# A change to a kernel

A Trainium2 kernel in Tile for eight cores. Each change is traced through the code before it is run; then its result is given, and at the end why.

## The inputs

From the reference program:

~~~python
D_MODEL = 1024
BATCH = 1
SEQ = 256
DEPTH = 2
CHUNK = 64
CONV_CH = 512
CONV_K = 31
RET_HEADS = 4
RET_DK = 64
RET_DV = 128
RET_QK_W = RET_HEADS * RET_DK
RET_V_W = RET_HEADS * RET_DV
MIX_W = CONV_CH + RET_V_W
IN_W = 2 * CONV_CH + 2 * RET_QK_W + 2 * RET_V_W
ROPE_BASE = 10000.0
D_FF = 3584
N_EXPERTS = 8
TOP_K = 2
MOE_BLOCK = 256
N_DENSE = (DEPTH + 1) // 2
N_MOE = DEPTH // 2
ALPHA = (2.0 * DEPTH) ** 0.25
BETA = (8.0 * DEPTH) ** -0.25
LN_EPS = 1e-5
kernel_name = 'hybrid_conv_retention_moe_block'
_drawn_inputs = setup_float32
def setup_float32(seed: int = 0) -> dict:
    key = jax.random.key(0)
    ks = jax.random.split(key, 20)
    def nrm(k, shape, scale):
        return jax.random.normal(k, shape, jnp.float32) * scale
    return {
        'x': nrm(ks[0], (BATCH, SEQ, D_MODEL), 1.0),
        'w_in': nrm(ks[1], (DEPTH, D_MODEL, IN_W), D_MODEL ** -0.5),
        'w_out': nrm(ks[2], (DEPTH, MIX_W, D_MODEL), BETA * MIX_W ** -0.5),
        'conv_w': nrm(ks[3], (DEPTH, CONV_K, CONV_CH), CONV_K ** -0.5),
        'conv_b': nrm(ks[4], (DEPTH, CONV_CH), 0.02),
        'conv_ln_g': 1.0 + nrm(ks[5], (DEPTH, CONV_CH), 0.02),
        'conv_ln_b': nrm(ks[6], (DEPTH, CONV_CH), 0.02),
        'ret_gn_g': 1.0 + nrm(ks[7], (DEPTH, RET_V_W), 0.02),
        'ln1_g': 1.0 + nrm(ks[8], (DEPTH, D_MODEL), 0.02),
        'ln1_b': nrm(ks[9], (DEPTH, D_MODEL), 0.02),
        'ln2_g': 1.0 + nrm(ks[10], (DEPTH, D_MODEL), 0.02),
        'ln2_b': nrm(ks[11], (DEPTH, D_MODEL), 0.02),
        'dense_w1': nrm(ks[12], (N_DENSE, D_MODEL, D_FF), D_MODEL ** -0.5),
        'dense_w3': nrm(ks[13], (N_DENSE, D_MODEL, D_FF), D_MODEL ** -0.5),
        'dense_w2': nrm(ks[14], (N_DENSE, D_FF, D_MODEL), BETA * D_FF ** -0.5),
        'moe_router': nrm(ks[15], (N_MOE, D_MODEL, N_EXPERTS), D_MODEL ** -0.5),
        'moe_w1': nrm(ks[16], (N_MOE, N_EXPERTS, D_MODEL, D_FF), D_MODEL ** -0.5),
        'moe_w3': nrm(ks[17], (N_MOE, N_EXPERTS, D_MODEL, D_FF), D_MODEL ** -0.5),
        'moe_w2': nrm(ks[18], (N_MOE, N_EXPERTS, D_FF, D_MODEL), BETA * D_FF ** -0.5),
    }
def setup_float32(seed=0):
    import zlib
    import numpy as np
    out = dict(_drawn_inputs(seed))
    spreads = {}
    factors = {'conv_b': 3.884, 'conv_ln_g': 4.613, 'conv_ln_b': 5.503, 'ret_gn_g': 6.316}
    for name, (base, spread) in spreads.items():
        noise = np.random.default_rng([zlib.crc32(name.encode()), seed]).standard_normal(out[name].shape)
        drawn = base * np.exp(spread * noise) if base else spread * noise
        out[name] = __import__('jax').numpy.asarray(drawn.astype(out[name].dtype))
    for name, factor in factors.items():
        out[name] = (out[name] * factor).astype(out[name].dtype)
    return out
def setup_inputs():
    return {k: jnp.asarray(v).astype(jnp.bfloat16) for k, v in setup_float32(0).items()}
~~~

## The kernel

This version passes the check below. Parts that the changes do not touch are left out, as marked.

~~~python
import numpy as np
import ml_dtypes
import concourse.bass as bass
from concourse import mybir
BF = mybir.dt.bfloat16
F32 = mybir.dt.float32
I32 = mybir.dt.int32
ACT = mybir.ActivationFunctionType
# ... lines 9 to 14 stand in the diff
FH = 1792
NF = 14
CAP = 256
BIG = 1000.0
def input_shard_spec():
    return {
# ... lines 21 to 24 left out
        "dense_w1": (None, None, A8),
        "dense_w3": (None, None, A8),
        "dense_w2": (None, A8, None),
        "moe_w1": (None, ("core_a", "core_b"), None, "hbm"),
        "moe_w3": (None, ("core_a", "core_b"), None, "hbm"),
        "moe_w2": (None, ("core_a", "core_b"), "hbm", None),
    }
def _tables():
# ... lines 33 to 53 left out
    lc[64:, 64:] = 1.0 / 128
    tri = (p[:, None] < p[None, :]).astype(np.float64)
    ones = np.ones((128, 128))
    sel4 = np.zeros((128, 128))
# ... lines 58 to 64 stand in the diff
def kernel(tc, ins, outs):
    nc = tc.nc
    out = outs[0]
    pid = nc.partition_id()
# ... lines 69 to 71 left out
    cb_d = nc.inline_tensor(cb_np, name="cst_bf")
    cf_d = nc.inline_tensor(cf_np, name="cst_fp")
    x = ins["x"]
    from contextlib import ExitStack
    with ExitStack() as es:
        cst = es.enter_context(tc.sbuf_pool(name="cst", bufs=1))
        big = es.enter_context(tc.sbuf_pool(name="big", bufs=1))
        wk = es.enter_context(tc.sbuf_pool(name="wk", bufs=1))
# ... lines 80 to 101 stand in the diff
        OFF_WO = OFF_A
        OFF_D1 = OFF_WO + 24576
        OFF_D3 = OFF_D1 + 7168
        OFF_D2 = OFF_D3 + 7168
# ... lines 106 to 118 stand in the diff
        VB = cst.tile([128, 2, 4], BF, name="VB")
        nc.gpsimd.memset(VB[:], 0.0)
        BT = cst.tile([128, 2, 8], BF, name="BT")
        nc.gpsimd.memset(BT[:], 0.0)
        with nc.allow_non_contiguous_dma(reason="small per-channel vectors"):
            cw = ins["conv_w"]
# ... lines 125 to 129 left out
            for two in range(2):
                nc.gpsimd.dma_start(out=VB[two * 64:two * 64 + 64, :, 0:1], in_=ins["conv_b"].rearrange("l (c o) -> c l o", o=1))
            nc.gpsimd.dma_start(out=VB[0:64, :, 1:2], in_=ins["conv_ln_g"].rearrange("l (c o) -> c l o", o=1))
            nc.gpsimd.dma_start(out=VB[64:128, :, 1:2], in_=ins["ret_gn_g"].rearrange("l (c o) -> c l o", o=1))
            for l in range(2):
                nc.gpsimd.dma_start(out=BT[0:64, l, :], in_=ins["conv_ln_b"][l].rearrange("(r p) -> p r", p=64))
        LNV = wk.tile([4, 4, 2, 256], BF, name="LNV", tag="k4", bufs=3)
        for i, n in enumerate(("ln1_g", "ln1_b", "ln2_g", "ln2_b")):
            nc.scalar.dma_start(out=LNV[:, i], in_=ins[n].rearrange("l (q f) -> q l f", q=4))
        xr = wk.tile([128, 256], BF, name="xr", tag="hk", bufs=6)
        xs = x[0, bass.ds(pid * 32, 32), :]
        for q in range(4):
            nc.scalar.dma_start(out=xr[q * 32:(q + 1) * 32, :], in_=xs[:, q * 256:(q + 1) * 256])
        def load_wout(l):
# ... lines 144 to 161 stand in the diff
        for e in range(2):
            for w, nm in enumerate(("moe_w1", "moe_w3")):
                tiles = []
                for c in range(2):
# ... lines 166 to 183 stand in the diff
        MHALF = cst.tile([128, 1], F32, name="MHALF")
        nc.gpsimd.memset(MHALF[:], -0.5)
        EPST = cst.tile([128, 1], F32, name="EPST")
        nc.gpsimd.memset(EPST[:], EPS)
        VF = cst.tile([128, 2, 4], F32, name="VF")
        nc.gpsimd.tensor_copy(out=VF[:], in_=VB[:])
        for l in range(2):
            nc.gpsimd.tensor_copy(out=SBs[l][0:64, :, 1, :],
                                  in_=VB[0:64, l, 1:2].unsqueeze(2).to_broadcast([64, 8, 32]))
        def swap_qk(l, eng):
            W = WIN[l]
            for half in range(2):
                dst = W[:, :, 256:384].rearrange("p k (a h f) -> p k a h f", a=2, h=2)[:, :, :, half, :]
                srcv = W[:, :, 128:256].rearrange("p k (a h f) -> p k a h f", a=2, h=2)[:, :, :, 1 - half, :]
                eng.tensor_copy(out=dst, in_=srcv)
        def make_dg(l):
            D = cst.tile([128, 16, 64], BF, name=f"DG{l}", tag="DG")
            nc.gpsimd.tensor_tensor(out=D[:], in0=IDD.unsqueeze(1).to_broadcast([128, 16, 64]),
                                    in1=WT[:, l, :].unsqueeze(2).to_broadcast([128, 16, 64]), op=ALU.mult)
            return D
        DG = [make_dg(0), None]
        swap_qk(0, nc.vector)
        swap_qk(1, nc.gpsimd)
        XT0 = wk.tile([128, 8, 256], BF, name="XT0", tag="k4", bufs=3)
        for a in range(2):
            p_ = pt((128, 8, 128), BF)
            for k in range(8):
# ... lines 211 to 245 stand in the diff
                nc.tensor.transpose(p_[:, j, :], hb[:, j * 128:(j + 1) * 128], IDENT)
            hts = wk.tile([128, 256], BF, tag="hk", name="hts", bufs=6)
            nc.vector.tensor_copy(out=hts[:], in_=p_[:].rearrange("p j c -> p (j c)"))
            HT = wk.tile([128, 8, 2, 4, 32], BF, tag="k4", name=name, bufs=3)
            exchange(HT[:].rearrange("p r j q t -> p r (j q t)"), hts[:], repeat="R p f -> S p R f")
            return lambda k: HT[:, :, k % 2, k // 2, :]
        res = wk.tile([128, 256], F32, name="res0", tag="hres", bufs=2)
        nc.vector.tensor_copy(out=res[:], in_=xr[:])
        def mixer(l, rhs_of, res):
            W = WIN[l]
            SB = SBs[l]
# ... lines 257 to 270 stand in the diff
            nc.vector.tensor_tensor(out=m2[:], in0=pqs[:, 0:256], in1=CS[:, 256:512], op=ALU.mult)
            Q = wk.tile([64, 256], BF, tag="hk", name="Q", bufs=6)
# ... lines 273 to 312 stand in the diff
            z, A = Z[:, :, 0, :], Z[:, :, 1, :]
            zq = wk.tile([128, 8, 32], BF, tag="hk", name="zq", bufs=6)
            nc.vector.tensor_tensor(out=zq[:], in0=z, in1=z, op=ALU.mult)
            pst = pt((128, 2, 4, 32))
            for w, src in ((0, z), (1, zq[:])):
                for R in range(8):
                    nc.tensor.matmul(pst[0:64, w], LC[:, 0:64], src[:, R, :].unsqueeze(1).to_broadcast([128, 4, 32]),
                                     start=(R == 0), stop=(R == 7), skip_group_check=True)
                for h in range(4):
                    for r2 in range(2):
                        nc.tensor.matmul(pst[64:128, w, h, :], LC[:, 64:128], src[:, 2 * h + r2, :],
                                         start=(r2 == 0), stop=(r2 == 1), skip_group_check=True)
            msq = wk.tile([128, 128], F32, tag="hk", name="msq", bufs=6)
            mean = pst[:, 0].rearrange("p h t -> p (h t)")
            e2 = pst[:, 1].rearrange("p h t -> p (h t)")
            nc.scalar.activation(out=msq[:], in_=mean, func=ACT.Square)
            zc = wk.tile([128, 4, 2, 32], F32, tag="w1", name="zc", bufs=4)
            nc.vector.tensor_tensor(out=zc[:], in0=z.rearrange("p (h two) t -> p h two t", two=2),
# ... lines 331 to 371 stand in the diff
            M = 128 if m < 3 else 64
            pa = pt((128, 2, 256))
            for w, D in ((0, D1), (1, D3)):
                for k in range(8):
                    nc.tensor.matmul(pa[0:M, w, :], D[:, k, m * 128:m * 128 + M], rhs1(k), start=(k == 0), stop=(k == 7),
                                     skip_group_check=True)
# ... lines 378 to 384 stand in the diff
                k = k2 * 2 + kk
                for m in range(4):
                    M = 128 if m < 3 else 64
# ... lines 388 to 408 stand in the diff
            off = OFF_D1 if e == 0 else OFF_W13
            for f in range(7):
                T = big.tile([128, 2, 1024], BF, name=f"w2_{e}{f}", offset=off)
# ... lines 412 to 420 stand in the diff
            for q in range(4):
                tot += cc.remote_dma_broadcast_einops(H[:, :, q, :], hb3[q * 32:(q + 1) * 32, :], remote_sem=cc.sems[0],
                                                      repeat="R (a b) f -> S (R b) a f", sizes={"a": 2})
            cc.wait_inc(cc.sems[0], tot, acquire=[H[:]])
        IDF = wk.tile([128, 128], F32, name="IDF", tag="hk", bufs=6)
        nc.gpsimd.tensor_copy(out=IDF[:], in_=IDENT)
        RF = wk.tile([128, 8, 8], F32, name="RF")
        nc.gpsimd.tensor_copy(out=RF[:], in_=RT[:])
        p_ = pt((128, 2, 128))
        for j in range(2):
            nc.tensor.transpose(p_[:, j, :], h3[:, j * 128:(j + 1) * 128], IDF[:])
        h3T = wk.tile([128, 2, 128], F32, name="h3T", tag="w1", bufs=4)
        nc.scalar.copy(out=h3T[:], in_=p_[:])
        plg = pt()
# ... lines 435 to 442 left out
        nc.vector.tensor_scalar(out=bs[:], in0=M8[:, 0:1], scalar1=M8[:, 1:2], scalar2=-0.5, op0=ALU.add, op1=ALU.mult)
# ... lines 444 to 449 left out
        for d in range(2):
            nc.vector.scalar_tensor_tensor(out=GS[:, :, d, :], in0=v4(tg), scalar=1.0, in1=v4(mk), op0=ALU.add, op1=ALU.mult)
        GT = wk.tile([128, 2, 2], F32, name="GT")
        exchange(GT[:], GS[:].rearrange("p j d e -> p (j d e)"), rearrange="R (a b) (S e) -> S (R b) a e", sizes={"a": 2, "S": 8})
        mb = wk.tile([128, 2, 2], BF, name="mb")
        nc.vector.tensor_scalar(out=mb[:], in0=GT[:], scalar1=0.0, scalar2=None, op0=ALU.is_gt)
        pp = pt()
        nc.tensor.matmul(pp[:, 0:4], TRI, mb[:].rearrange("p a e -> p (a e)"), start=True, stop=False, skip_group_check=True)
        nc.tensor.matmul(pp[:, 2:4], ONES, mb[:, 0, :], start=False, stop=True, skip_group_check=True)
        nc.tensor.matmul(pp[:, 8:10], ONES, mb[:, 0, :], start=True, stop=False, skip_group_check=True)
        nc.tensor.matmul(pp[:, 8:10], ONES, mb[:, 1, :], start=False, stop=True, skip_group_check=True)
        pos = wk.tile([128, 2, 2], F32, name="pos")
        nc.vector.scalar_tensor_tensor(out=pos[:].rearrange("p a e -> p (a e)"), in0=mb[:].rearrange("p a e -> p (a e)"),
                                       scalar=-BIG, in1=pp[:, 0:4], op0=ALU.mult, op1=ALU.add)
        CN = wk.tile([128, 4], F32, name="CN")
        nc.vector.tensor_scalar(out=CN[:, 0:2], in0=pp[:, 8:10], scalar1=8.0, scalar2=256.0, op0=ALU.max, op1=ALU.min)
        nc.vector.tensor_scalar(out=CN[:, 2:4], in0=pp[:, 8:10], scalar1=128.0, scalar2=255.0, op0=ALU.is_gt, op1=ALU.mult)
# ... lines 467 to 472 stand in the diff
            for a in range(2):
                nc.vector.tensor_scalar(out=S[e][:, a, :], in0=IOTA, scalar1=pos[:, a, e:e + 1], scalar2=None, op0=ALU.is_equal)
        for e in range(2):
            for a in range(2):
                nc.vector.tensor_scalar(out=SG[e][:, a, :], in0=IOTA, scalar1=pos[:, a, e:e + 1], scalar2=GT[:, a, e:e + 1],
                                        op0=ALU.is_equal, op1=ALU.mult)
        XG = [big.tile([128, 8, 256], BF, name=f"XG{e}", offset=OFF_A + 8192 + 4096 * e) for e in range(2)]
        for e in range(2):
            for k2 in range(4):
                px = pt((128, 2, 256))
# ... lines 483 to 489 stand in the diff
                else:
                    nc.scalar.copy(out=XG[e][:, k2 * 2:k2 * 2 + 2, :], in_=px[:])
        PGt = wk.tile([128, 2, 2, 8, 2, 16], BF, name="PG", tag="k4", bufs=3)
        PG = [[PGt[:, e, sb] for sb in range(2)] for e in range(2)]
        for e in range(2):
            p_ = pt((128, 2, 2, 128), BF)
            for sb in range(2):
                for a in range(2):
# ... lines 498 to 558 stand in the diff
            eng.dma_start(out=out[0, :, q * 256:(q + 1) * 256].rearrange("(r t) f -> t r f", t=32), in_=FO[q * 32:(q + 1) * 32])
~~~

## The check

Each version is built for the chip and then run in the instruction-level simulator with its race detector on. The run must end, and the outputs must be finite and agree with the reference within bounds. A version can fail by a data race, a semaphore race, a deadlock, NaN or inf, wrong values, a read of memory that it has not written, or a refusal by the build. The simulator fills memory that was never written with NaN and refuses most reads of bytes that still belong to an earlier tile. Tile gives a tile its slot at its first write; tiles of one tag take their slots in the order in which the code first writes them, while other ready work may be reordered; a deadlock over slots is found when the kernel is built.

## Change 1, to the kernel above

~~~diff
--- before.py
+++ after.py
@@ -9,6 +9,7 @@
 ALU = mybir.AluOpType
 AX = mybir.AxisListType
 GROUPS = [list(range(8))]
+SYNC = mybir.DependencyInfo(mybir.DependencyClass.Sync, mybir.DependencyReason.DATA)
 A8 = ("core_a", "core_b", "hbm")
 ALPHA = (2.0 * 2) ** 0.25
 EPS = 1e-5
@@ -58,7 +59,7 @@
     for q in range(4):
         sel4[q, q * 32:(q + 1) * 32] = 1.0
     cb = np.concatenate([ident, idd, lc, tri, ones, sel4], 1).astype(bf)
-    mq = 0.25 * ((p[:, None] % 32) == (p[None, :] % 32))
+    mq = (1.0 / 1024) * ((p[:, None] % 32) == (p[None, :] % 32))
     iota = np.broadcast_to(np.arange(256)[None, :] - BIG, (128, 256))
     cf = np.concatenate([mq, iota], 1).astype(np.float32)
     return cs, dm, cb, cf
@@ -80,22 +81,30 @@
         ps = es.enter_context(tc.psum_pool(name="ps", bufs=8))
         def pt(shape=(128, 512), dt=F32):
             return ps.tile(list(shape), dt, tag="ps", name="ps")
+        window = []
+        def bulk(out, in_, eng=None, after=None):
+            d = (eng or nc.sync).dma_start(out=out, in_=in_)
+            if len(window) >= 5:
+                tc.add_manual_dep(d.ins, window[-5], SYNC)
+            if after is not None:
+                tc.add_manual_dep(d.ins, after, SYNC)
+            window.append(d.ins.name)
         xt = wk.tile([128, 2, 1024], BF, name="xt", tag="k4", bufs=3)
-        for a in range(2):
-            nc.sync.dma_start(out=xt[:, a, :], in_=x[0, a * 128:(a + 1) * 128, :])
+        nc.sync.dma_start(out=xt[:, 0, :], in_=x[0, 0:128, :])
+        nc.scalar.dma_start(out=xt[:, 1, :], in_=x[0, 128:256, :])
         CB = cst.tile([128, 704], BF, name="CB")
-        nc.scalar.dma_start(out=CB[:], in_=cb_d[:, :])
+        nc.sync.dma_start(out=CB[:], in_=cb_d[:, :])
         IDENT, IDD, LC, TRI, ONES = CB[:, 0:128], CB[:, 128:192], CB[:, 192:320], CB[:, 320:448], CB[:, 448:576]
         SEL4 = CB[0:4, 576:704]
         w_in, w_out = ins["w_in"], ins["w_out"]
-        def load_win(l, off):
+        h64 = (pid // 2) * 64
+        c64 = pid * 64
+        def load_win(l, off, engs, fn):
             W = big.tile([128, 8, 512], BF, name=f"win{l}", offset=off)
             src = w_in[l].rearrange("(k p) f -> p k f", p=128)
-            h64 = (pid // 2) * 64
-            c64 = pid * 64
-            for (dst, base, dyn) in ((128, 1024, h64), (192, 1280, h64), (384, 1536, c64),
-                                     (0, 0, c64), (64, 512, c64), (448, 2048, c64)):
-                nc.sync.dma_start(out=W[:, :, dst:dst + 64], in_=src[:, :, bass.ds(dyn + base, 64)])
+            for (dst, base, dyn), eng in zip(((0, 0, c64), (64, 512, c64), (128, 1024, h64), (192, 1280, h64),
+                                              (384, 1536, c64), (448, 2048, c64)), engs):
+                fn(W[:, :, dst:dst + 64], src[:, :, bass.ds(dyn + base, 64)], eng)
             return W
         OFF_W13 = 0
         OFF_A = 114688
@@ -106,13 +115,13 @@
         OFF_WI0 = OFF_D2 + 8192
         OFF_WI1 = OFF_WO + 16384
         WIN = [None, None]
-        WIN[0] = load_win(0, OFF_WI0)
+        WIN[0] = load_win(0, OFF_WI0, [nc.scalar, nc.sync] * 3, lambda o, i, e: e.dma_start(out=o, in_=i))
         CS = wk.tile([128, 512], F32, name="CS")
         nc.sync.dma_start(out=CS[:], in_=cs_d[:, :])
         DM = wk.tile([128, 384], F32, name="DM")
         nc.sync.dma_start(out=DM[:], in_=dm_d[bass.ds(pid // 2, 1), :, :].rearrange("o p f -> (o p) f"))
         CF = cst.tile([128, 384], F32, name="CF")
-        nc.scalar.dma_start(out=CF[:], in_=cf_d[:, :])
+        nc.sync.dma_start(out=CF[:], in_=cf_d[:, :])
         MQ, IOTA = CF[:, 0:128], CF[:, 128:384]
         WT = cst.tile([128, 2, 16], BF, name="WT")
         nc.gpsimd.memset(WT[:], 0.0)
@@ -144,18 +153,22 @@
             W = big.tile([128, 8, 1024], BF, name=f"wout{l}", offset=OFF_WO)
             lo = w_out[l, 0:512, :].rearrange("(r p) d -> p r d", p=64)
             hi = w_out[l, 512:1024, :].rearrange("(r p) d -> p r d", p=64)
-            nc.sync.dma_start(out=W[0:64], in_=lo)
-            nc.sync.dma_start(out=W[64:128], in_=hi)
+            for r in range(4):
+                bulk(W[0:64, 2 * r:2 * r + 2], lo[:, 2 * r:2 * r + 2])
+                bulk(W[64:128, 2 * r:2 * r + 2], hi[:, 2 * r:2 * r + 2])
             return W
         WOUT = [load_wout(0), None]
         D1 = big.tile([128, 8, 448], BF, name="D1", offset=OFF_D1)
         D3 = big.tile([128, 8, 448], BF, name="D3", offset=OFF_D3)
         D2 = big.tile([128, 4, 1024], BF, name="D2", offset=OFF_D2)
-        nc.sync.dma_start(out=D1[:], in_=ins["dense_w1"][0].rearrange("(k p) f -> p k f", p=128))
-        nc.sync.dma_start(out=D3[:], in_=ins["dense_w3"][0].rearrange("(k p) f -> p k f", p=128))
-        nc.sync.dma_start(out=D2[:, 0:3], in_=ins["dense_w2"][0, 0:384].rearrange("(m p) d -> p m d", p=128))
-        nc.sync.dma_start(out=D2[0:64, 3], in_=ins["dense_w2"][0, 384:448])
-        WIN[1] = load_win(1, OFF_WI1)
+        for D, nm in ((D1, "dense_w1"), (D3, "dense_w3")):
+            src = ins[nm][0].rearrange("(k p) f -> p k f", p=128)
+            for kk in range(4):
+                bulk(D[:, 2 * kk:2 * kk + 2], src[:, 2 * kk:2 * kk + 2])
+        for m in range(3):
+            bulk(D2[:, m], ins["dense_w2"][0, m * 128:(m + 1) * 128])
+        bulk(D2[0:64, 3], ins["dense_w2"][0, 384:448])
+        WIN[1] = load_win(1, OFF_WI1, [nc.sync] * 6, bulk)
         RT = wk.tile([128, 8, 8], BF, name="RT")
         nc.sync.dma_start(out=RT[:], in_=ins["moe_router"][0].rearrange("(k p) e -> p k e", p=128))
         W13 = [[None, None], [None, None]]
@@ -166,18 +179,12 @@
                     T = big.tile([128, 8, 896], BF, name=f"w13_{e}{w}{c}", offset=OFF_W13 + ((e * 2 + c) * 2 + w) * 14336)
                     tiles.append(T)
                 W13[e][w] = tiles
-        for e in range(2):
-            for c in range(2):
-                for w, nm in enumerate(("moe_w1", "moe_w3")):
-                    src = ins[nm][0, e].rearrange("(k p) f -> p k f", p=128)
-                    for kk in range(2):
-                        nc.sync.dma_start(out=W13[e][w][c][:, kk * 4:(kk + 1) * 4, :],
-                                          in_=src[:, kk * 4:(kk + 1) * 4, c * 896:(c + 1) * 896])
-        LNB = cst.tile([128, 4, 2, 256], BF, name="LNB")
-        for i in range(4):
-            p_ = pt()
-            nc.tensor.matmul(p_[:], SEL4, LNV[:, i].rearrange("q l f -> q (l f)"), start=True, stop=True)
-            nc.scalar.copy(out=LNB[:, i].rearrange("p l f -> p (l f)"), in_=p_[:])
+        def load_w13(e, c):
+            for w, nm in enumerate(("moe_w1", "moe_w3")):
+                src = ins[nm][0, e].rearrange("(k p) f -> p k f", p=128)
+                for kk in range(8):
+                    bulk(W13[e][w][c][:, kk, :], src[:, kk, c * 896:(c + 1) * 896])
+        load_w13(0, 0)
         SBs = [cst.tile([128, 8, 2, 32], BF, name=f"SB{l}") for l in range(2)]
         U = cst.tile([128, 288], BF, name="U")
         nc.gpsimd.memset(U[:], 0.0)
@@ -211,35 +218,44 @@
                 nc.tensor.transpose(p_[:, k, :], xt[:, a, k * 128:(k + 1) * 128], IDENT)
             nc.vector.tensor_copy(out=XT0[:, 0:4, a * 128:(a + 1) * 128], in_=p_[:, 0:4])
             nc.scalar.copy(out=XT0[:, 4:8, a * 128:(a + 1) * 128], in_=p_[:, 4:8])
+        LNB = cst.tile([128, 4, 2, 256], BF, name="LNB")
+        for i in range(4):
+            p_ = pt()
+            nc.tensor.matmul(p_[:], SEL4, LNV[:, i].rearrange("q l f -> q (l f)"), start=True, stop=True)
+            nc.scalar.copy(out=LNB[:, i].rearrange("p l f -> p (l f)"), in_=p_[:])
+        def prefetch(func, dep):
+            j = cst.tile([128, 1], F32, name="junk", tag="junk")
+            return nc.scalar.activation(out=j[0:dep.shape[0]], in_=dep, func=func)
         def exchange(dst, src, **kw):
             with tc.collective(replica_groups=GROUPS, shared_outs=[dst], sems=1) as cc:
                 inc = cc.remote_dma_broadcast_einops(dst, src, remote_sem=cc.sems[0], **kw)
                 cc.wait_inc(cc.sems[0], inc, acquire=[dst])
-        def layernorm(y, l, which, h32, hb):
-            st = wk.tile([128, 6], F32, tag="ln_st", name="st")
-            nc.vector.bn_stats(out=st[:], in_=y[:])
-            mv = wk.tile([128, 2], F32, tag="ln_mv", name="mv")
-            nc.vector.bn_aggr(out=mv[:], in_=st[:])
-            mv2 = wk.tile([128, 2], F32, tag="ln_mv2", name="mv2")
-            nc.vector.tensor_copy(out=mv2[:, 0:1], in_=mv[:, 0:1])
-            nc.vector.scalar_tensor_tensor(out=mv2[:, 1:2], in0=mv[:, 0:1], scalar=mv[:, 0:1], in1=mv[:, 1:2],
+        def residual_ln(po, res, l, which, h32, hb, nxt):
+            y = wk.tile([128, 256], F32, tag="y", name="y")
+            sm = wk.tile([128, 2], F32, tag="ln_sm", name="sm")
+            nc.vector.scalar_tensor_tensor(out=y[:], in0=res[:], scalar=ALPHA, in1=po, op0=ALU.mult, op1=ALU.add,
+                                           accum_out=sm[:, 0:1])
+            t = wk.tile([128, 256], F32, tag="w1", name="t", bufs=4)
+            nc.vector.scalar_tensor_tensor(out=t[:], in0=y[:], scalar=1.0, in1=y[:], op0=ALU.mult, op1=ALU.mult,
+                                           accum_out=sm[:, 1:2])
+            prefetch(ACT.Abs_reciprocal_sqrt, sm[:, 0:1])
+            p_ = pt()
+            nc.tensor.matmul(p_[:, 0:2], MQ, sm[:], start=True, stop=True)
+            var = wk.tile([128, 2], F32, tag="ln_var", name="var")
+            nc.vector.tensor_scalar(out=var[:, 0:1], in0=p_[:, 0:1], scalar1=p_[:, 0:1], scalar2=None, op0=ALU.mult)
+            nc.vector.tensor_scalar(out=var[:, 1:2], in0=p_[:, 1:2], scalar1=var[:, 0:1], scalar2=0.0, op0=ALU.subtract, op1=ALU.max)
+            rs = wk.tile([128, 1], F32, tag="ln_rs", name="rs")
+            nc.scalar.activation(out=rs[:], in_=var[:, 1:2], func=ACT.Abs_reciprocal_sqrt, bias=EPST[:])
+            yc = wk.tile([128, 256], F32, tag="w1", name="yc", bufs=4)
+            nc.vector.scalar_tensor_tensor(out=yc[:], in0=y[:], scalar=p_[:, 0:1], in1=LNB[:, which, l, :],
+                                           op0=ALU.subtract, op1=ALU.mult)
+            nc.vector.scalar_tensor_tensor(out=hb[:], in0=yc[:], scalar=rs[:], in1=LNB[:, which + 1, l, :],
                                            op0=ALU.mult, op1=ALU.add)
-            p_ = pt()
-            nc.tensor.matmul(p_[:, 0:2], MQ, mv2[:], start=True, stop=True)
-            ms = wk.tile([128, 2], F32, tag="ln_ms", name="ms")
-            nc.vector.tensor_copy(out=ms[:], in_=p_[:, 0:2])
-            var = wk.tile([128, 1], F32, tag="ln_var", name="var")
-            nc.vector.scalar_tensor_tensor(out=var[:], in0=ms[:, 0:1], scalar=ms[:, 0:1], in1=ms[:, 1:2],
-                                           op0=ALU.mult, op1=ALU.subtract)
-            nc.vector.tensor_scalar(out=var[:], in0=var[:], scalar1=-1.0, scalar2=EPS, op0=ALU.mult, op1=ALU.add)
-            rs = wk.tile([128, 1], F32, tag="ln_rs", name="rs")
-            nc.gpsimd.tensor_tensor(out=rs[:], in0=var[:], in1=MHALF[:], op=ALU.pow)
-            t = wk.tile([128, 256], F32, tag="w1", name="t", bufs=4)
-            nc.vector.tensor_scalar(out=t[:], in0=y[:], scalar1=ms[:, 0:1], scalar2=rs[:], op0=ALU.subtract, op1=ALU.mult)
-            nc.vector.tensor_tensor(out=t[:], in0=t[:], in1=LNB[:, which, l, :], op=ALU.mult)
-            nc.vector.tensor_tensor(out=hb[:], in0=t[:], in1=LNB[:, which + 1, l, :], op=ALU.add)
+            if nxt is not None:
+                prefetch(nxt, rs[:])
             if h32 is not None:
-                nc.vector.tensor_tensor(out=h32[:], in0=t[:], in1=LNB[:, which + 1, l, :], op=ALU.add)
+                nc.vector.scalar_tensor_tensor(out=h32[:], in0=yc[:], scalar=rs[:], in1=LNB[:, which + 1, l, :],
+                                               op0=ALU.mult, op1=ALU.add)
         def to_T_and_gather(hb, name):
             p_ = pt((128, 2, 128), BF)
             for j in range(2):
@@ -257,14 +273,22 @@
             def proj(c0, c1, out):
                 for k in range(8):
                     nc.tensor.matmul(out, W[:, k, c0:c1], rhs_of(k), start=(k == 0), stop=(k == 7))
+            pab = pt()
+            proj(0, 128, pab[:, 0:256])
             pqk = pt()
             proj(128, 256, pqk[:, 0:256])
             pqs = pt()
             proj(256, 384, pqs[:, 0:256])
-            pab = pt()
-            proj(0, 128, pab[:, 0:256])
-            pg = pt()
-            proj(384, 512, pg[:, 0:256])
+            th = wk.tile([64, 256], F32, tag="w1", name="th", bufs=4)
+            nc.scalar.activation(out=th[:], in_=pab[64:128, 0:256], func=ACT.Tanh, scale=0.5)
+            nc.vector.scalar_tensor_tensor(out=U[0:64, 30:286], in0=th[:], scalar=1.0, in1=pab[0:64, 0:256],
+                                           op0=ALU.add, op1=ALU.mult)
+            nc.vector.tensor_copy(out=U[64:128, 29:285], in_=U[0:64, 30:286])
+            pcv = pt()
+            for i in range(16):
+                for hf in range(2):
+                    nc.tensor.matmul(pcv[hf * 64:hf * 64 + 64, 0:128], DG[l][:, i, :],
+                                     U[:, 2 * i + 128 * hf:2 * i + 128 * hf + 128], start=(i == 0), stop=(i == 15))
             m1 = wk.tile([128, 256], F32, tag="w1", name="m1", bufs=4)
             m2 = wk.tile([128, 256], F32, tag="w1", name="m2", bufs=4)
             nc.vector.tensor_tensor(out=m1[:], in0=pqk[:, 0:256], in1=CS[:, 0:256], op=ALU.mult)
@@ -273,40 +297,33 @@
             K = wk.tile([64, 256], BF, tag="hk", name="K", bufs=6)
             nc.vector.tensor_tensor(out=Q[:], in0=m1[0:64], in1=m2[0:64], op=ALU.add)
             nc.vector.tensor_tensor(out=K[:], in0=m1[64:128], in1=m2[64:128], op=ALU.add)
-            V = wk.tile([128, 2, 64], BF, tag="V", name="V")
+            pg = pt()
+            proj(384, 512, pg[:, 0:256])
+            for hf in range(2):
+                nc.scalar.activation(out=SB[0:64, hf * 4:hf * 4 + 4, 0, :],
+                                     in_=pcv[hf * 64:hf * 64 + 64, 0:128].rearrange("p (s t) -> p s t", s=4),
+                                     func=ACT.Identity, bias=VF[hf * 64:hf * 64 + 64, l, 0:1])
             VTt = wk.tile([64, 256], BF, tag="hk", name="VTt", bufs=6)
             nc.scalar.copy(out=VTt[:], in_=pg[0:64, 0:256])
-            pv = pt((128, 2, 64), BF)
-            for a in range(2):
-                nc.tensor.transpose(pv[:, a, :], VTt[:, a * 128:(a + 1) * 128], IDENT[0:64, 0:64])
-            nc.vector.tensor_copy(out=V[:], in_=pv[:])
-            th = wk.tile([64, 256], F32, tag="w1", name="th", bufs=4)
-            nc.scalar.activation(out=th[:], in_=pab[64:128, 0:256], func=ACT.Tanh, scale=0.5)
-            nc.vector.scalar_tensor_tensor(out=U[0:64, 30:286], in0=th[:], scalar=1.0, in1=pab[0:64, 0:256],
-                                           op0=ALU.add, op1=ALU.mult)
-            nc.vector.tensor_copy(out=U[64:128, 29:285], in_=U[0:64, 30:286])
-            sg = wk.tile([128, 256], BF, tag="hk", name="sg", bufs=6)
-            nc.scalar.activation(out=sg[64:128, :], in_=pg[64:128, 0:256], func=ACT.Silu)
-            nc.vector.tensor_scalar(out=SB[64:128, :, 1, :], in0=sg[64:128, :].rearrange("p (s t) -> p s t", s=8),
-                                    scalar1=VF[64:128, l, 1:2], scalar2=None, op0=ALU.mult)
             psc = pt()
             nc.tensor.matmul(psc[:, 0:256], K[:, 0:128], Q[:], start=True, stop=True)
             nc.tensor.matmul(psc[:, 256:384], K[:, 128:256], Q[:, 128:256], start=True, stop=True)
             ST = wk.tile([128, 384], BF, tag="ST", name="ST")
             nc.vector.tensor_tensor(out=ST[:], in0=psc[:, 0:384], in1=DM[:], op=ALU.mult)
-            pcv = pt()
-            for i in range(16):
-                for hf in range(2):
-                    nc.tensor.matmul(pcv[hf * 64:hf * 64 + 64, 0:128], DG[l][:, i, :],
-                                     U[:, 2 * i + 128 * hf:2 * i + 128 * hf + 128], start=(i == 0), stop=(i == 15))
+            V = wk.tile([128, 2, 64], BF, tag="V", name="V")
+            pv = pt((128, 2, 64), BF)
+            for a in range(2):
+                nc.tensor.transpose(pv[:, a, :], VTt[:, a * 128:(a + 1) * 128], IDENT[0:64, 0:64])
+            nc.vector.tensor_copy(out=V[:], in_=pv[:])
+            sg = wk.tile([128, 256], BF, tag="hk", name="sg", bufs=6)
+            nc.scalar.activation(out=sg[64:128, :], in_=pg[64:128, 0:256], func=ACT.Silu)
+            prefetch(ACT.Abs_reciprocal_sqrt, sg[64:128, 0:1])
             pr = pt()
             nc.tensor.matmul(pr[64:128, 0:256], V[:, 0, :], ST[:, 0:256], start=True, stop=False)
             nc.tensor.matmul(pr[64:128, 128:256], V[:, 1, :], ST[:, 256:384], start=False, stop=True)
-            for hf in range(2):
-                nc.scalar.activation(out=SB[0:64, hf * 4:hf * 4 + 4, 0, :],
-                                     in_=pcv[hf * 64:hf * 64 + 64, 0:128].rearrange("p (s t) -> p s t", s=4),
-                                     func=ACT.Identity, bias=VF[hf * 64:hf * 64 + 64, l, 0:1])
             nc.vector.tensor_copy(out=SB[64:128, :, 0, :], in_=pr[64:128, 0:256].rearrange("p (s t) -> p s t", s=8))
+            nc.gpsimd.tensor_scalar(out=SB[64:128, :, 1, :], in0=sg[64:128, :].rearrange("p (s t) -> p s t", s=8),
+                                    scalar1=VF[64:128, l, 1:2], scalar2=None, op0=ALU.mult)
             Z = wk.tile([128, 8, 2, 32], BF, tag="Z", name="Z")
             exchange(Z[:].rearrange("p r s t -> p r (s t)"), SB[:].rearrange("p r s t -> p (r s t)"),
                      rearrange="R p (S f) -> S p R f")
@@ -331,41 +348,38 @@
                                     in1=pst[:, 0].unsqueeze(2).to_broadcast([128, 4, 2, 32]), op=ALU.subtract)
             vr = wk.tile([128, 128], F32, tag="hk", name="vr", bufs=6)
             nc.vector.tensor_tensor(out=vr[:], in0=e2, in1=msq[:], op=ALU.subtract)
-            nc.scalar.activation(out=vr[:], in_=vr[:], func=ACT.Sqrt, bias=EPST[:])
+            nc.vector.tensor_scalar(out=vr[:], in0=vr[:], scalar1=0.0, scalar2=None, op0=ALU.max)
             rsd = wk.tile([128, 4, 32], F32, tag="hk", name="rsd", bufs=6)
-            nc.vector.reciprocal(out=rsd[:].rearrange("p h t -> p (h t)"), in_=vr[:])
-            nc.vector.tensor_tensor(out=zc[:], in0=zc[:], in1=rsd[:].unsqueeze(2).to_broadcast([128, 4, 2, 32]), op=ALU.mult)
+            nc.scalar.activation(out=rsd[:].rearrange("p h t -> p (h t)"), in_=vr[:], func=ACT.Abs_reciprocal_sqrt, bias=EPST[:])
+            prefetch(ACT.Silu, rsd[:, 0, 0:1])
             zc8 = zc[:].rearrange("p h two t -> p (h two) t")
             nc.vector.tensor_tensor(out=zc8, in0=zc8, in1=A, op=ALU.mult)
-            MX = wk.tile([128, 8, 32], BF, tag="hk", name="MX", bufs=6)
-            nc.vector.tensor_tensor(out=MX[:], in0=zc8, in1=BT[:, l, :].unsqueeze(2).to_broadcast([128, 8, 32]), op=ALU.add)
+            nc.vector.tensor_tensor(out=zc[:], in0=zc[:], in1=rsd[:].unsqueeze(2).to_broadcast([128, 4, 2, 32]), op=ALU.mult)
             MX2 = wk.tile([128, 8, 32], BF, tag="hk", name="MX2", bufs=6)
-            nc.scalar.activation(out=MX2[0:64], in_=MX[0:64], func=ACT.Silu)
-            nc.scalar.copy(out=MX2[64:128], in_=MX[64:128])
+            MX = wk.tile([64, 8, 32], F32, tag="w1", name="MX", bufs=4)
+            nc.vector.tensor_tensor(out=MX[:], in0=zc8[0:64], in1=BT[0:64, l, :].unsqueeze(2).to_broadcast([64, 8, 32]), op=ALU.add)
+            nc.gpsimd.tensor_copy(out=MX2[64:128], in_=zc8[64:128])
+            nc.scalar.activation(out=MX2[0:64], in_=MX[:], func=ACT.Silu)
             po = pt()
             for R in range(8):
                 for q in range(4):
                     nc.tensor.matmul(po[q * 32:(q + 1) * 32, 0:256], MX2[:, R, :], WOUT[l][:, R, q * 256:(q + 1) * 256],
                                      start=(R == 0), stop=(R == 7), tile_position=(0, q * 32))
-            y = wk.tile([128, 256], F32, tag="y", name="y")
-            nc.vector.scalar_tensor_tensor(out=y[:], in0=res[:], scalar=ALPHA, in1=po[:, 0:256], op0=ALU.mult, op1=ALU.add)
-            return y
-        def reduce_tokens(PT, res, RZ):
-            exchange(RZ[:].rearrange("p r k t -> p r (k t)"), PT[:].rearrange("p s k t -> p (s k t)"),
+            return po[:, 0:256]
+        def send_half(PTh, RZh):
+            exchange(RZh.rearrange("p r k t -> p r (k t)"), PTh.rearrange("p s k t -> p (s k t)"),
                      rearrange="R p (S f) -> S p R f")
-            po = pt()
-            for q in range(4):
+        def sum_half(po, RZh, hf):
+            for q in range(2):
                 for j in range(2):
                     for R in range(8):
-                        nc.tensor.matmul(po[q * 32:(q + 1) * 32, j * 128:(j + 1) * 128], RZ[:, R, q * 2 + j, :], IDENT,
-                                         start=(R == 0), stop=(R == 7), tile_position=(0, q * 32), skip_group_check=True)
-            y = wk.tile([128, 256], F32, tag="y", name="y")
-            nc.vector.scalar_tensor_tensor(out=y[:], in0=res[:], scalar=ALPHA, in1=po[:, 0:256], op0=ALU.mult, op1=ALU.add)
-            return y
-        y = mixer(0, lambda k: XT0[:, k, :], res)
+                        qq = hf * 2 + q
+                        nc.tensor.matmul(po[qq * 32:(qq + 1) * 32, j * 128:(j + 1) * 128], RZh[:, R, q * 2 + j, :], IDENT,
+                                         start=(R == 0), stop=(R == 7), tile_position=(0, qq * 32), skip_group_check=True)
+        po = mixer(0, lambda k: XT0[:, k, :], res)
         h1 = wk.tile([128, 256], F32, tag="hres", name="h1", bufs=2)
         hb = wk.tile([128, 256], BF, tag="hk", name="hb", bufs=6)
-        layernorm(y, 0, 0, h1, hb)
+        residual_ln(po, res, 0, 0, h1, hb, ACT.Silu)
         rhs1 = to_T_and_gather(hb, "HT1")
         AC = big.tile([128, 4, 256], BF, name="AC", offset=OFF_WI0)
         for m in range(4):
@@ -378,7 +392,9 @@
             sa = wk.tile([128, 256], F32, tag="w1", name="sa", bufs=4)
             nc.scalar.activation(out=sa[0:M], in_=pa[0:M, 0, :], func=ACT.Silu)
             nc.vector.tensor_tensor(out=AC[0:M, m, :], in0=sa[0:M], in1=pa[0:M, 1, :], op=ALU.mult)
-        PT = wk.tile([128, 8, 8, 32], BF, tag="k4", name="PT", bufs=3)
+        ptt = wk.tile([128, 2, 8, 4, 32], BF, tag="k4", name="PT", bufs=3)
+        rzt = wk.tile([128, 2, 8, 4, 32], BF, tag="k4", name="RZ", bufs=3)
+        po = pt()
         for k2 in range(4):
             pp = pt((128, 2, 256))
             for kk in range(2):
@@ -388,21 +404,28 @@
                     nc.tensor.matmul(pp[:, kk, :], D2[0:M, m, k * 128:(k + 1) * 128], AC[0:M, m, :], start=(m == 0), stop=(m == 3),
                                      skip_group_check=True)
                 src = pp[:, kk, :].rearrange("p (s t) -> p s t", s=8)
+                dst = ptt[:, k // 4, :, k % 4, :]
                 if kk == 0:
-                    nc.scalar.copy(out=PT[:, :, k, :], in_=src)
+                    nc.scalar.copy(out=dst, in_=src)
                 else:
-                    nc.vector.tensor_copy(out=PT[:, :, k, :], in_=src)
-        y = reduce_tokens(PT, h1, wk.tile([128, 8, 8, 32], BF, tag="k4", name="RZ", bufs=3))
+                    nc.vector.tensor_copy(out=dst, in_=src)
+            if k2 % 2 == 1:
+                send_half(ptt[:, k2 // 2], rzt[:, k2 // 2])
+        for hf in range(2):
+            sum_half(po, rzt[:, hf], hf)
         h2 = wk.tile([128, 256], F32, tag="hres", name="h2", bufs=2)
         hb2 = wk.tile([128, 256], BF, tag="hk", name="hb2", bufs=6)
-        layernorm(y, 0, 2, h2, hb2)
+        residual_ln(po[:, 0:256], h1, 0, 2, h2, hb2, ACT.Silu)
         rhs2 = to_T_and_gather(hb2, "HT2")
+        load_w13(0, 1)
         WOUT[1] = load_wout(1)
+        load_w13(1, 0)
+        load_w13(1, 1)
         DG[1] = make_dg(1)
-        y = mixer(1, rhs2, h2)
+        po = mixer(1, rhs2, h2)
         h3 = wk.tile([128, 256], F32, tag="hres", name="h3", bufs=2)
         hb3 = wk.tile([128, 256], BF, tag="hk", name="hb3", bufs=6)
-        layernorm(y, 1, 0, h3, hb3)
+        residual_ln(po, h2, 1, 0, h3, hb3, ACT.Tanh)
         W2 = []
         for e in range(2):
             row = []
@@ -412,9 +435,12 @@
                 off += 4096
                 row.append(T)
             W2.append(row)
-        order = sorted(((e, f) for e in range(2) for f in range(7)), key=lambda ef: ef)
-        for e, f in order:
-            nc.sync.dma_start(out=W2[e][f][:], in_=ins["moe_w2"][0, e, f * 256:(f + 1) * 256].rearrange("(m p) d -> p m d", p=128))
+        def load_w2(e):
+            for f in range(7):
+                src = ins["moe_w2"][0, e, f * 256:(f + 1) * 256].rearrange("(m p) d -> p m d", p=128)
+                for m in range(2):
+                    bulk(W2[e][f][:, m], src[:, m])
+        load_w2(0)
         H = big.tile([128, 2, 4, 256], BF, name="H", offset=OFF_A)
         with tc.collective(replica_groups=GROUPS, shared_outs=[H[:]], sems=1) as cc:
             tot = 0
@@ -467,6 +493,12 @@
         nc.vector.tensor_scalar(out=CN[:, 2:4], in0=CN[:, 2:4], scalar1=1.0, scalar2=None, op0=ALU.add)
         CI = wk.tile([128, 4], I32, name="CI")
         nc.vector.tensor_copy(out=CI[:], in_=CN[:])
+        for e in range(2):
+            for eng in (nc.tensor, nc.vector, nc.scalar):
+                n = eng.value_load(CI[0:1, e:e + 1], min_val=8, max_val=256)
+                eng.move_shape([eng.shape_register(e)], [[(1, n)]])
+            n = nc.tensor.value_load(CI[0:1, 2 + e:3 + e], min_val=1, max_val=256)
+            nc.tensor.move_shape([nc.tensor.shape_register(2 + e)], [[(1, n)]])
         S = [big.tile([128, 2, 256], BF, name=f"S{e}", offset=OFF_A + 4096 + 1024 * e) for e in range(2)]
         SG = [big.tile([128, 2, 256], BF, name=f"SG{e}", offset=OFF_A + 6144 + 1024 * e) for e in range(2)]
         for e in range(2):
@@ -483,7 +515,9 @@
                 for kk in range(2):
                     k = k2 * 2 + kk
                     for a in range(2):
-                        nc.tensor.matmul(px[:, kk, :], H[:, a, k // 2, (k % 2) * 128:(k % 2) * 128 + 128], S[e][:, a, :],
+                        nc.tensor.matmul(px[:, kk, :].shape_from_register(nc.tensor.shape_register(e)),
+                                         H[:, a, k // 2, (k % 2) * 128:(k % 2) * 128 + 128],
+                                         S[e][:, a, :].shape_from_register(nc.tensor.shape_register(e)),
                                          start=(a == 0), stop=(a == 1), skip_group_check=True)
                 if k2 % 2 == 0:
                     nc.vector.tensor_copy(out=XG[e][:, k2 * 2:k2 * 2 + 2, :], in_=px[:])
@@ -498,61 +532,97 @@
                     nc.tensor.transpose(p_[:, sb, a, :], SG[e][:, a, sb * 128:(sb + 1) * 128], IDENT)
             for sb in range(2):
                 nc.vector.tensor_copy(out=PG[e][sb], in_=p_[:, sb].rearrange("p a (r b) -> p r a b", r=8))
-        NN = CAP
-        AE = [big.tile([128, NF, 256], BF, name=f"AE{e}", offset=(OFF_A + 16384, OFF_W13 + 49152)[e]) for e in range(2)]
-        for e in range(2):
-            for f in range(NF):
+        dyn = lambda ap, r: ap.shape_from_register(nc.tensor.shape_register(r))
+        AE = [big.tile([128, NF, 256], BF, name=f"AE{e}", offset=(OFF_A + 16384, OFF_W13 + 28672)[e]) for e in range(2)]
+        OFF_T = OFF_W13 + 28672 + 7168
+        Y = [big.tile([128, 2, 8, 128], BF, name=f"Y{e}", offset=OFF_T + e * 4096) for e in range(2)]
+        YT = [big.tile([128, 8, 256], BF, name=f"YT{e}", offset=OFF_T + 8192 + e * 4096) for e in range(2)]
+        pt2 = big.tile([128, 2, 8, 4, 32], BF, name="PT2", offset=OFF_T + 16384)
+        rz2 = wk.tile([128, 2, 8, 4, 32], BF, tag="k4", name="RZ2", bufs=3)
+        def up(e, fs):
+            for f in fs:
                 pa = pt((128, 2, 256))
                 for w in range(2):
                     Wt = W13[e][w][f // 7]
                     for k in range(8):
-                        nc.tensor.matmul(pa[:, w, :], Wt[:, k, (f % 7) * 128:(f % 7) * 128 + 128], XG[e][:, k, :],
+                        nc.tensor.matmul(dyn(pa[:, w, :], e), Wt[:, k, (f % 7) * 128:(f % 7) * 128 + 128], dyn(XG[e][:, k, :], e),
                                          start=(k == 0), stop=(k == 7), skip_group_check=True)
                 sa = wk.tile([128, 256], F32, tag="w1", name="sa", bufs=4)
                 nc.scalar.activation(out=sa[:], in_=pa[:, 0, :], func=ACT.Silu)
                 nc.vector.tensor_tensor(out=AE[e][:, f, :], in0=sa[:], in1=pa[:, 1, :], op=ALU.mult)
-        Y = [big.tile([128, 2, 8, 128], BF, name=f"Y{e}", offset=OFF_W13 + 28672 + e * 4096) for e in range(2)]
-        for e in range(2):
-            YT = big.tile([128, 8, 256], BF, name=f"YT{e}", offset=OFF_W13 + 28672 + 8192 + 12288 * e)
-            for k2 in range(4):
-                py = pt((128, 2, 256))
+        def down(e, k2):
+            py = pt((128, 2, 256))
+            for kk in range(2):
+                k = k2 * 2 + kk
+                for f in range(NF):
+                    nc.tensor.matmul(dyn(py[:, kk, :], e), W2[e][f // 2][:, f % 2, k * 128:(k + 1) * 128], dyn(AE[e][:, f, :], e),
+                                     start=(f == 0), stop=(f == NF - 1), skip_group_check=True)
+            for kk in range(2):
+                k = k2 * 2 + kk
+                if kk == 0:
+                    nc.vector.tensor_copy(out=YT[e][:, k, :].shape_from_register(nc.vector.shape_register(e)),
+                                          in_=py[:, kk, :].shape_from_register(nc.vector.shape_register(e)))
+                else:
+                    nc.scalar.activation(out=YT[e][:, k, :].shape_from_register(nc.scalar.shape_register(e)),
+                                         in_=py[:, kk, :].shape_from_register(nc.scalar.shape_register(e)), func=ACT.Identity)
+        def flip(e, k2):
+            p_ = pt((128, 2, 2, 128), BF)
+            for sb in range(2):
                 for kk in range(2):
-                    k = k2 * 2 + kk
-                    for f in range(NF):
-                        nc.tensor.matmul(py[:, kk, :], W2[e][f // 2][:, f % 2, k * 128:(k + 1) * 128], AE[e][:, f, :],
-                                         start=(f == 0), stop=(f == NF - 1), skip_group_check=True)
-                if k2 % 2 == 0:
-                    nc.vector.tensor_copy(out=YT[:, k2 * 2:k2 * 2 + 2, :], in_=py[:])
-                else:
-                    nc.scalar.copy(out=YT[:, k2 * 2:k2 * 2 + 2, :], in_=py[:])
-            for sb in range(2):
-                p_ = pt((128, 8, 128), BF)
-                for k in range(8):
-                    nc.tensor.transpose(p_[:, k, :], YT[:, k, sb * 128:(sb + 1) * 128], IDENT)
-                if sb == 0:
-                    nc.vector.tensor_copy(out=Y[e][:, sb], in_=p_[:])
-                else:
-                    nc.scalar.copy(out=Y[e][:, sb], in_=p_[:])
-        PT2 = big.tile([128, 8, 8, 32], BF, name="PT2", offset=OFF_W13 + 28672 + 12288)
-        for k2 in range(4):
+                    nc.tensor.transpose(p_[:, sb, kk, :], YT[e][:, k2 * 2 + kk, sb * 128:(sb + 1) * 128], IDENT)
+            dst = Y[e][:, :, k2 * 2:k2 * 2 + 2, :].rearrange("p s k d -> p s (k d)")
+            src = p_[:].rearrange("p s k d -> p s (k d)")
+            if e == 0:
+                nc.scalar.copy(out=dst, in_=src)
+            else:
+                nc.vector.tensor_copy(out=dst, in_=src)
+        def combine(k2):
             pp = pt((128, 2, 256))
             for kk in range(2):
                 k = k2 * 2 + kk
                 i = 0
                 for e in range(2):
                     for sb in range(2):
-                        nc.tensor.matmul(pp[:, kk, :], Y[e][:, sb, k, :], PG[e][sb].rearrange("p r a b -> p (r a b)"),
-                                         start=(i == 0), stop=(i == 3), skip_group_check=True)
+                        o, r = pp[:, kk, :], PG[e][sb].rearrange("p r a b -> p (r a b)")
+                        if sb == 1:
+                            o, r = dyn(o, 2 + e), dyn(r, 2 + e)
+                        nc.tensor.matmul(o, Y[e][:, sb, k, :], r, start=(i == 0), stop=(i == 3), skip_group_check=True)
                         i += 1
                 src = pp[:, kk, :].rearrange("p (s t) -> p s t", s=8)
+                dst = pt2[:, k // 4, :, k % 4, :]
                 if kk == 0:
-                    nc.scalar.copy(out=PT2[:, :, k, :], in_=src)
+                    nc.scalar.copy(out=dst, in_=src)
                 else:
-                    nc.vector.tensor_copy(out=PT2[:, :, k, :], in_=src)
-        y = reduce_tokens(PT2, h3, big.tile([128, 8, 8, 32], BF, name="RZ2", offset=OFF_W13 + 28672 + 16384))
+                    nc.vector.tensor_copy(out=dst, in_=src)
+            if k2 % 2 == 1:
+                send_half(pt2[:, k2 // 2], rz2[:, k2 // 2])
+        up(0, range(7))
+        load_w2(1)
+        up(0, range(7, NF))
+        for e in range(2):
+            nc.gpsimd.memset(YT[e][:], 0.0)
+        up(1, range(NF))
+        for k2 in range(4):
+            down(0, k2)
+            if k2 > 0:
+                flip(0, k2 - 1)
+        for k2 in range(4):
+            down(1, k2)
+            if k2 == 0:
+                flip(0, 3)
+            else:
+                flip(1, k2 - 1)
+            if k2 > 1:
+                combine(k2 - 2)
+        flip(1, 3)
+        combine(2)
+        combine(3)
+        po = pt()
+        for hf in range(2):
+            sum_half(po, rz2[:, hf], hf)
         hb4 = wk.tile([128, 256], BF, tag="hk", name="hb4", bufs=6)
-        layernorm(y, 1, 2, None, hb4)
-        FO = big.tile([128, 8, 256], BF, name="FO", offset=OFF_W13 + 28672 + 24576)
+        residual_ln(po[:, 0:256], h3, 1, 2, None, hb4, None)
+        FO = wk.tile([128, 8, 256], BF, name="FO", tag="k4", bufs=3)
         exchange(FO[:], hb4[:], repeat="R p f -> S p R f")
         for q in range(4):
             eng = (nc.sync, nc.scalar)[q % 2]
~~~

### Trace

1. The diff, in order.
 - `SYNC` dependency constant; `mq` becomes 1/1024.
 - `bulk` with a five-deep `window`; `load_win` takes engines and a function; loads move between queues and are cut smaller.
 - `load_w13` replaces the loop; the LNB matmuls move behind the XT0 transposes.
 - `prefetch` (tag "junk"); `residual_ln` replaces `layernorm` (tags y, ln_sm, w1, ln_var, ln_rs, one PSUM tile).
 - Mixer reordered; Sqrt plus reciprocal becomes Abs_reciprocal_sqrt; MX moves to w1; a copy and a multiply move to GpSimd.
 - `reduce_tokens` splits into `send_half` and `sum_half` on `ptt`/`rzt` (k4).
 - `load_w2` and `load_w13` are placed later.
 - Shape registers e and 2+e are loaded from CI.
 - px, pa, py and the combine matmuls take register shapes; Y, YT, PT2 and AE1 move; RZ2 and FO go to k4.

2. Window. For the sixth bulk DMA `len(window)` is 5 and `window[-5]` names the first, an older DMA. For DMA i the target is i-5, so every edge points back and no cycle arises. WOUT[1] sits on the sync queue behind mixer 0's reads, and mixer 0 needs nothing issued after it there. The visible order gives no cycle.

3. LayerNorm. `sm` columns hold the sums of y and y² over 256 features. MQ joins four partitions with equal p%32: 4·256 = 1024, so 1/1024 gives both means. `var[:,0:1]` is mean², then E[y²]-mean² is clamped at 0, and EPST enters as bias. `yc` is (y-mean)·g, and `hb` is yc·rs+b. This agrees with the old formula. Each DVE instruction has at most one tensor input from PSUM; the Trainium skill's page "PSUM — Partial Sum Buffer" excludes pointer scalars from its limit of one.

4. Prefetch. `dep` is sm, sg[64:128, 0:1], rs or rsd, all written just before. `j[0:64]` fits the 64-row case. An infinity would need a zero input; a sum of 256 values or a Silu output of exactly zero is unlikely.

5. Mixer. Does any read precede its write? `pab` feeds th, then U, then pcv; pg feeds VTt and sg; ST and V precede pr. PSUM tiles per mixer up to pr: pab, pqk, pqs, pcv, pg, psc, pv, pr, eight for eight slots. MX2 rows 64..127 lose the BT addition, but `nc.gpsimd.memset(BT[:], 0.0)` and the load into rows 0:64 leave those at zero. GpSimd operands sg, VF, SB, zc8 and MX2 are SBUF. Clean.

6. Halves. For k=5: half 1, index 1, stored in `ptt[:, 1, :, 1, :]`. In `sum_half` hf=1, q=0, j=1 gives index 1 and qq=2, which is 5//2. For k=0 qq=0, for k=7 qq=3. The layout agrees. Both exchanges write disjoint halves of one tile, each with its own `wait_inc`.

7. Slots of k4, three: xt, LNV, XT0; then HT1, PT, RZ; then HT2, PG, RZ2; then FO. HT1 waits for xt, already transposed; PT for LNV, read by LNB; RZ for XT0. HT2 takes HT1's slot after the dense layer. FO takes HT2's after mixer 1. No holder waits on a later taker.
 In the mixer and `residual_ln`, w1 has four: th, m1, m2, then zc, MX, t, yc; each is released by work traced earlier.

8. Offsets. W2 for e=1 covers 0..28672, which is w13 e=0 c=0, last read in `up(0, range(7))` before `load_w2(1)`. AE1 is 28672..35840, Y 35840..44032, YT 44032..52224, PT2 52224..56320, all inside e=0 c=1 (28672..57344), last read by `up(0, range(7, NF))`. The YT memsets come after that. AE0 ends at OFF_A+16384+7168 = OFF_A+23552, below OFF_D1 at OFF_A+24576. Clean.

9. Counts. `CN[:, 0:2]` is the token count bounded to 8..256; 256 tokens times 2 over 8 experts averages 64 per expert. Registers 2+e hold 1 for a count up to 128, else 256. CI is written before `value_load`, on each engine that uses the shape.

10. px with n = 64. `nc.tensor.matmul(px[:, kk, :].shape_from_register(...)...)` writes columns 0..63 for kk=0 and 256..319 for kk=1 of the 512-column bank. Then `nc.vector.tensor_copy(out=XG[e][:, k2 * 2:k2 * 2 + 2, :], in_=px[:])` reads all 512 columns. Who writes 64..255 and 320..511 under the name px? No line does. The eight slots have all held other `ps` tiles by then, so these bytes hold an earlier tile's data. Before the change the matmul covered all 256 columns. Does `start=True` fill them? The same PSUM page says that it clears bits, not data, so it does not.

11. Could the count be 256, closing the gap? Only for an expert chosen by every token; with a random router no core should have both of its experts there. The gap remains on every schedule.

12. Does the tail spoil values? XG tail columns are cut off by `dyn(XG[e][:, k, :], e)`; AE tails likewise in `down`. YT is copied with register shapes over a memset of zero, so Y's tail rows are finite zeros, and PG is zero there. Combine with one column for sb=1 adds 0 to column 0. Numerically the result would hold; the issue is the read itself.

13. The same read recurs in `up`: pa gets n columns, while `in_=pa[:, 0, :]` (Silu) and `in1=pa[:, 1, :]` read 256. Only the py copies match their written range. In `combine` the first matmul writes all 256, so its full read is covered.

14. Weighing. Ordering, slots, offsets and arithmetic close. The open fault is the full read of px after a register-sized write. It is met in the first gather of the expert layer, before the pa read, and is independent of schedule. The check refuses most reads of bytes that belong to an earlier tile, so that is the expected first failure. What keeps a pass possible is that the unwritten columns never reach an output, should ownership be tracked per tile rather than per byte. The forecast is a stale PSUM read.

Verdict before the run: it reads memory that it has not written, or goes out of bounds (chance of passing: 36 in 100).

### Result

The version read memory that it had not written, or went out of bounds.

~~~text
concourse.bass_interp.WorkerFailure: Worker process crashed during simulation: 1 (exit code 1), 2 (exit code 1), 3 (exit code 1), 5 (exit code 1), 6 (exit code 1), 7 (exit code 1), 8 (exit code 1)
Worker 1 raised RuntimeError: Attempt to read data for psum tensor ps_1204 (id: 44) accessed memory that's potentially conflicting with
- ps_520 (line 83, id: 20)
(The other workers' errors are in this exception's `raised`, and on stderr.)
~~~

## Trying a fix

Step 10 found this. Worker 1's `ps_1204` (id 44) is likely the first `px`, counting printed `pt()` calls from one; `ps_520` (id 20) is then the dense layer's second `pa`, same slot, whose columns remain beyond the register-sized matmul. Step 13's `pa` in `up` needs the same initialisation.

~~~diff
--- before.py
+++ after.py
@@ -513,4 +513,5 @@
             for k2 in range(4):
                 px = pt((128, 2, 256))
+                nc.vector.memset(px[:], 0.0)
                 for kk in range(2):
                     k = k2 * 2 + kk
@@ -543,4 +544,5 @@
             for f in fs:
                 pa = pt((128, 2, 256))
+                nc.vector.memset(pa[:], 0.0)
                 for w in range(2):
                     Wt = W13[e][w][f // 7]
~~~

The memsets make every later-read column belong to the new tile, while the register-shaped matmuls overwrite their live columns with `start=True`. The tails are then finite zeros. No tile is added, and `py` already limits its reads. The first write of each tile moves to VectorE, in the code's order. The remaining risk is a second fault in the dynamic shapes or the late exchanges, which this run never reached. Chance of passing: 73 in 100.

The patched version passed the check.

The run confirms that, once px and pa are zeroed whole, the full-width reads pass; the version was not run on a chip. The patch cures the fault and keeps the register-sized matmuls, but adds 36 VectorE writes that the matmuls must follow. No run tested either memset alone. Counting to px left out lines 435 to 442, so that identification stays a guess. The readers could instead take register shapes, as those of `py` do.

## Why change 1 failed

The rule is the checker's: it refuses most reads of bytes that still belong to an earlier tile, the full-width read here among them, and `start=True` writes none beyond the matmul's output, as the Trainium skill's page on PSUM bears out. Before the change, full-width matmuls covered both reads.

By the code a chip's result would not suffer: a stale column stays in its own column of XG or AE, and the `dyn` reads leave it out. The memsets therefore change no output there; they make the reads defined, as the check demands.

The trace in hindsight. Steps 10 and 13 decided it, and the clearing of the `py` copies in step 13 holds. The result settles step 14's doubt: a stale byte is refused although it never reaches an output. That px rather than pa was met first stays likely. Step 11's claim that no core fills both experts rests on the draw, and step 4's claim about zeros is a likelihood. The patched version's pass bears out the closed points on order, slots and offsets.

To carry over. When a change narrows a matmul's output by a register-held shape, compare every reader of that PSUM tile with the narrowed range; a reader left at full width needs the rest written in that same tile.
